# A change to a kernel

A Trainium2 kernel in raw Bass. Each change is traced through the code before it is run; then its result is given, and at the end why.

## The inputs

From the reference program:

~~~python
D_MODEL = 1024
BATCH = 1
SEQ = 512
DEPTH = 1
DEC_BATCH = 8
DEC_SEQ = 4
PAST_LEN = 4096
PAGE_SIZE = 128
D_MIX = D_MODEL
D_POOL = D_MIX // 2
D_CONV = D_MIX - D_POOL
POOL_WINDOWS = (2, 4, 8, 16)
N_POOL_GROUPS = len(POOL_WINDOWS)
POOL_GROUP = D_POOL // N_POOL_GROUPS
POOL_STATE = max(POOL_WINDOWS) - 1
N_CONV_HEADS = 8
CONV_W = 3
CONV_STATE = CONV_W - 1
D_IN = D_POOL + 3 * D_CONV
N_EXPERTS = 32
TOP_K = 4
D_FF = D_MODEL
SWIGLU_LIMIT = 7.0
SWIGLU_ALPHA = 1.702
MOE_BLOCK = 128
EPS = 1e-5
kernel_name = "hybrid_pool_shortconv_moe_adaln_step"
_drawn_inputs = setup_inputs
def setup_inputs(seed: int = 0) -> dict:
    key = jax.random.key(seed)
    ks = jax.random.split(key, 26)
    f32 = jnp.float32
    nrm = lambda k, shape, s: (jax.random.normal(k, shape, f32) * s)
    L = DEPTH
    return {
        "x_prompt": nrm(ks[0], (BATCH, SEQ, D_MODEL), 1.0),
        "x_sample": nrm(ks[1], (DEC_BATCH, DEC_SEQ, D_MODEL), 1.0),
        "state_pool": nrm(ks[2], (L, DEC_BATCH, POOL_STATE, D_POOL), 1.0),
        "state_conv": nrm(ks[3], (L, DEC_BATCH, CONV_STATE, D_CONV), 1.0),
        "c_prompt": nrm(ks[4], (BATCH, D_MODEL), 1.0),
        "c_sample": nrm(ks[5], (DEC_BATCH, D_MODEL), 1.0),
        "norm1": 1.0 + nrm(ks[6], (L, D_MODEL), 0.02),
        "norm2": 1.0 + nrm(ks[7], (L, D_MODEL), 0.02),
        "w_ada": nrm(ks[8], (L, D_MODEL, 6 * D_MODEL), 0.5 * D_MODEL ** -0.5),
        "b_ada": nrm(ks[9], (L, 6 * D_MODEL), 0.02),
        "w_in": nrm(ks[10], (L, D_MODEL, D_IN), D_MODEL ** -0.5),
        "w_pool": nrm(ks[11], (L, N_POOL_GROUPS, POOL_GROUP, POOL_GROUP), POOL_GROUP ** -0.5),
        "pool_scale": 1.0 + nrm(ks[12], (L, D_POOL), 0.1),
        "w_conv": nrm(ks[13], (L, CONV_W, D_CONV), CONV_W ** -0.5),
        "w_out": nrm(ks[14], (L, D_MIX, D_MODEL), D_MIX ** -0.5),
        "w_router": nrm(ks[15], (L, D_MODEL, N_EXPERTS), D_MODEL ** -0.5),
        "b_router": nrm(ks[16], (L, N_EXPERTS), 0.01),
        "w_gate": nrm(ks[17], (L, N_EXPERTS, D_MODEL, D_FF), D_MODEL ** -0.5),
        "b_gate": nrm(ks[18], (L, N_EXPERTS, D_FF), 0.02),
        "w_up": nrm(ks[19], (L, N_EXPERTS, D_MODEL, D_FF), D_MODEL ** -0.5),
        "b_up": nrm(ks[20], (L, N_EXPERTS, D_FF), 0.02),
        "w_down": nrm(ks[21], (L, N_EXPERTS, D_FF, D_MODEL), D_FF ** -0.5),
        "b_down": nrm(ks[22], (L, N_EXPERTS, D_MODEL), 0.02),
        "final_norm": 1.0 + nrm(ks[23], (D_MODEL,), 0.02),
    }
def setup_inputs(seed=0):
    import zlib
    import numpy as np
    out = dict(_drawn_inputs(seed))
    spreads = {}
    factors = {'norm2': 3.49,
     'b_router': 5.018,
     'b_gate': 8.0,
     'b_up': 8.0,
     'b_down': 28.159,
     'final_norm': 8.446}
    for name, (base, spread) in spreads.items():
        noise = np.random.default_rng([zlib.crc32(name.encode()), seed]).standard_normal(out[name].shape)
        drawn = base * np.exp(spread * noise) if base else spread * noise
        out[name] = __import__('jax').numpy.asarray(drawn.astype(out[name].dtype))
    for name, factor in factors.items():
        out[name] = (out[name] * factor).astype(out[name].dtype)
    return out
~~~

## The kernel

This version passes the check below. Parts that the changes do not touch are left out, as marked.

~~~python
from contextlib import ExitStack
import concourse.bass as bass
from concourse import mybir
ALU = mybir.AluOpType
ACT = mybir.ActivationFunctionType
AX = mybir.AxisListType
F32 = mybir.dt.float32
F32R = mybir.dt.float32r
BF16 = mybir.dt.bfloat16
I32 = mybir.dt.int32
U32 = mybir.dt.uint32
P = 128
D = 1024
KT = D // P
SEQ = 512
DEC_B, DEC_T = 8, 4
NS = DEC_B * DEC_T
PT = SEQ // P
TT = PT + 1
NTOK = SEQ + NS
NC = 1 + DEC_B
DP = 512
GR = DP // P
WINDOWS = (2, 4, 8, 16)
PAST = 15
CPAST = 2
E = 32
TOPK = 4
LIMIT = 7.0
ALPHA = 1.702
EPS = 1e-5
HALF = 512
CW = 256
ADA_CH = 6 * D // CW
IN_CH = 4 * DP // CW
OUT_CH = D // CW
DENSE_CH = ADA_CH + IN_CH + OUT_CH
# ... lines 38 to 44 stand in the diff
QW = D // Q
PARTS = 6
SH1, SC1, G1, SH2, SC2, G2 = range(PARTS)
CPAD = P // Q
ROWS = TOPK * NTOK
SKIP = 1 << 20
EXTRA = -(-NTOK // P) - 1
def hybrid_step(nc, x_prompt, x_sample, state_pool, state_conv, c_prompt, c_sample, norm1, norm2,
                w_ada, b_ada, w_in, w_pool, pool_scale, w_conv, w_out, w_router, b_router,
                w_gate, b_gate, w_up, b_up, w_down, b_down, final_norm,
                y_prompt, y_sample, new_pool_prompt, new_conv_prompt, new_pool_sample, new_conv_sample):
    h2_dram = nc.dram_tensor("h2_rows", (NTOK, D), F32).ap()
    y_dram = nc.dram_tensor("expert_rows", (ROWS, D), F32).ap()
    top = ExitStack()
    with top:
        def sem(name):
            return top.enter_context(nc.semaphore(name))
        def keep(name, shape, dt=F32):
            return top.enter_context(nc.sbuf_tensor(name, shape, dt))
        psum = [top.enter_context(nc.psum_tensor(f"acc{i}", [P, 2, HALF], F32)) for i in range(4)]
        acc_g, acc_u, acc_y, tp = psum
        raw = [keep(f"raw{s}", [P, SLOT_F]) for s in range(SLOTS)]
        x_sb = keep("x_sb", [P, TT, D])
        mod = keep("mod", [P, PARTS * QW])
        bias_t = [keep(f"bias_{m}", [2 * E, D], F32R) for m in ("gate", "up", "down")]
        ident = keep("ident", [P, P])
        iota_m = keep("iota_m", [P, P])
        p_col = keep("p_col", [P, 1])
        rank_m = keep("rank_m", [P, TT, E + 1])
        cnt = keep("cnt", [P, E])
        start = keep("start", [P, E])
        skip = keep("skip", [P, E + 1])
        y_row = keep("y_row", [P, E])
        slot_f = keep("slot_f", [P, TT, TOPK])
        slot_i = keep("slot_i", [P, TT, TOPK], U32)
        gates = keep("gates", [P, TT, TOPK])
        tok_bf = keep("tok_bf", [P, TT, 2], BF16)
        expert_id2 = keep("expert_id2", [2 * E, E + 1])
        pmod = keep("pmod", [2 * E, 1])
        n_ov_i = keep("n_ov_i", [P, 1], I32)
        ov_expert = keep("ov_expert", [P, MAX_OV])
        ov_expert_i = keep("ov_expert_i", [P, MAX_OV], I32)
        ov_base = keep("ov_base", [P, MAX_OV])
        sel_p = keep("sel_p", [P, Q, P])
        sel_s = keep("sel_s", [P, Q, NS])
        ss = keep("ss", [P, TT])
        rstd = keep("rstd", [P, TT])
        eps_c = keep("eps_c", [P, 1])
        raw_loaded = [sem(f"raw_loaded{s}") for s in range(SLOTS)]
        part = ExitStack()
        def sb(name, shape, dt=F32):
            return part.enter_context(nc.sbuf_tensor(name, shape, dt))
        c_sg = sb("c_sg", [P, KT, NC])
        c_act = sb("c_act", [P, KT, CPAD])
        n1_rows = sb("n1_rows", [P, QW])
        n2_rows = sb("n2_rows", [P, QW])
        junk = sb("junk", [P, D])
        h_row = [sb(f"h_row{i}", [P, D]) for i in range(2)]
        h_t = sb("h_t", [P, KT, NTOK])
        mix_t = h_t
        uext = sb("uext", [P, GR, PAST + SEQ])
        uext_s = sb("uext_s", [P, GR, DEC_B, PAST + DEC_T])
        vext = sb("vext", [P, GR, CPAST + SEQ])
        vext_s = sb("vext_s", [P, GR, DEC_B, CPAST + DEC_T])
        gate_b = sb("gate_b", [P, GR, NTOK])
        gate_c = sb("gate_c", [P, GR, NTOK])
        pooled = sb("pooled", [P, GR, NTOK])
        conv = h_t[:, GR:2 * GR, :]
        wsum = [sb(f"wsum{i}", [P, PAST + SEQ]) for i in range(2)]
        g1_bc = sb("g1_bc", [P, D])
        c_rows = g1_bc[0:NC, :]
        g1_bc_s = sb("g1_bc_s", [NS, D])
        a2_bc = sb("a2_bc", [P, 2, D])
        a2_bc_s = gate_c[0:NS, :, :].rearrange("p g n -> p (g n)")[:, 0:2 * D].rearrange("p (a n) -> p a n", a=2)
        b_raw = [a2_bc[0:2 * E, 0, :], a2_bc[0:2 * E, 1, :], junk[0:2 * E, :]]
        par = sb("par", [P, 4 * GR])
        par_rows = sb("par_rows", [4 * GR, P])
        wpool_sb = sb("wpool_sb", [P, GR, P])
        wr_sb = sb("wr_sb", [P, KT, E])
        br_bc = sb("br_bc", [P, E])
# ... lines 125 to 223 left out
        def expert_src(kind, e, c):
            w = {"g": w_gate, "u": w_up, "d": w_down}[kind]
            rows = w[0].rearrange("e (c k p) n -> e c p k n", k=KC, p=P)
            return rows[e, c] if isinstance(e, int) else rows[bass.ds(e, 1), c].rearrange("a p k n -> (a p) k n")
        FIRST_STREAM = [("g", 0, c) for c in range(MCH)] + [("u", 0, c) for c in range(MCH)]
# ... lines 229 to 234 left out
        def _(sp):
# ... lines 236 to 244 left out
            def first(n):
# ... lines 246 to 249 left out
            for n in range(SLOTS - OUT_CH):
                first(n)
# ... lines 252 to 255 left out
            for n in range(SLOTS - OUT_CH, SLOTS):
                first(n)
# ... lines 258 to 262 left out
            def step(ins):
                step.n += 1
                ins.then_inc(pool_step, 1)
                pool.wait_ge(pool_step, step.n)
# ... lines 267 to 443 left out
        def _(dve):
            def step(ins):
                step.n += 1
                ins.then_inc(dve_step, 1)
                dve.wait_ge(dve_step, step.n)
# ... lines 449 to 451 left out
            dve.tensor_tensor(c_act[:, :, 0:NC], c_ps, c_sg[:, :, :], ALU.mult).then_inc(c_ready, 1)
            dve.wait_ge(rows_loaded, 16 * 3 * Q)
            def add_ada(p):
                dve.wait_ge(ada_done, ADA_AT[p] + 1)
                v = mod[:, p * QW:(p + 1) * QW]
                dve.tensor_tensor(v, v, modp, ALU.add).then_inc(ada_added, 1)
            def scale_rows(p, norm):
                dve.wait_ge(ada_added, ADA_AT[p] + 1)
                v = mod[:, p * QW:(p + 1) * QW]
                dve.scalar_tensor_tensor(out=v, in0=v, scalar=1.0, in1=norm[:, :], op0=ALU.add,
                                         op1=ALU.mult).then_inc(scale_ready, 1)
            def normalise(t, scale_, shift_, base):
# ... lines 464 to 469 left out
                step(dve.scalar_tensor_tensor(out=h, in0=x_sb[0:r, t, :], scalar=rstd[0:r, t:t + 1],
                                              in1=scale_, op0=ALU.mult, op1=ALU.mult))
                dve.tensor_tensor(h, h, shift_, ALU.add).then_inc(h_ready, 1)
# ... lines 473 to 483 left out
            def windows(src_, n, ext, buf):
                cur, w, i = src_, 1, 0
                while w < n:
                    o = buf[i % 2]
                    step(dve.tensor_tensor(o[..., 2 * w - 1:ext], cur[..., 2 * w - 1:ext],
                                           cur[..., w - 1:ext - w], ALU.add))
# ... lines 490 to 493 left out
            for g, w in enumerate(WINDOWS):
                dve.wait_ge(z_evac, g + 1)
                s = windows(uext[:, g, :], w, PAST + SEQ, [wsum[0][:, :], wsum[1][:, :]])
                step(dve.scalar_tensor_tensor(out=pooled[:, g, w - 1:SEQ], in0=s[:, PAST + w - 1:PAST + SEQ],
                                              scalar=1.0 / w, in1=uext[:, g, PAST + w - 1:PAST + SEQ],
                                              op0=ALU.mult, op1=ALU.subtract))
                step(dve.tensor_tensor(s[:, PAST:PAST + w - 1], s[:, PAST:PAST + w - 1], inv_n[:, 0:w - 1], ALU.mult))
# ... lines 501 to 508 left out
            for g in range(GR):
# ... lines 510 to 512 left out
                dve.tensor_tensor(vext[:, g, CPAST:CPAST + SEQ], zp[f % 4], gate_c[:, g, 0:SEQ], ALU.mult)\
# ... lines 514 to 517 left out
            def taps(v, y, b, g, ready):
                n = y.shape[-1]
                tap = [par[:, (1 + j) * GR + g:(1 + j) * GR + g + 1] for j in range(3)]
                step(dve.tensor_scalar(y, v[..., 0:n], tap[0], None, ALU.mult))
                step(dve.scalar_tensor_tensor(out=y, in0=v[..., 1:1 + n], scalar=tap[1], in1=y,
                                              op0=ALU.mult, op1=ALU.add))
                step(dve.scalar_tensor_tensor(out=y, in0=v[..., 2:2 + n], scalar=tap[2], in1=y,
                                              op0=ALU.mult, op1=ALU.add))
                if b is not None:
                    dve.tensor_tensor(y, y, b, ALU.mult).then_inc(ready, 1)
# ... lines 528 to 534 left out
            for g in range(GR):
                dve.tensor_tensor(vext_s[:, g, :, CPAST:CPAST + DEC_T],
                                  zs[:, 2 * GR + g, :].rearrange("p (s t) -> p s t", t=DEC_T),
                                  gate_c[:, g, SEQ:NTOK].rearrange("p (s t) -> p s t", t=DEC_T),
                                  ALU.mult).then_inc(v_ready, 1)
            bufs = [b[:, 0:DEC_B * (PAST + DEC_T)].rearrange("p (s r) -> p s r", s=DEC_B) for b in wsum]
            for g, w in enumerate(WINDOWS):
                s = windows(uext_s[:, g, :, :], w, PAST + DEC_T, bufs)
                dve.scalar_tensor_tensor(out=pooled[:, g, SEQ:NTOK].rearrange("p (s t) -> p s t", t=DEC_T),
                                         in0=s[:, :, PAST:PAST + DEC_T], scalar=1.0 / w,
                                         in1=uext_s[:, g, :, PAST:PAST + DEC_T],
                                         op0=ALU.mult, op1=ALU.subtract).then_inc(pooled_s_ready, 1)
# ... lines 547 to 552 left out
            def best(t, src_):
                r = norm_rows(t)
                step(dve.tensor_tensor(logit[0:r, t, :], src_, br_bc[0:r, :], ALU.add))
# ... lines 556 to 560 left out
                with nc.allow_low_precision("zeros and ones are exact"):
                    step(dve.tensor_reduce(mask_bf[0:r, t, :], onehot[0:r, t, :, :].rearrange("p k e -> p e k"),
                                           AX.X, ALU.add))
            dve.wait_ge(tp_free, TP["s2"] + 1)
            for t in range(TT):
# ... lines 566 to 573 left out
                step(dve.tensor_tensor(h, m, g1, ALU.mult))
                dve.tensor_tensor(x_sb[0:r, t, :], x_sb[0:r, t, :], h, ALU.add).then_inc(x1_ready, 1)
# ... lines 576 to 596 left out
            step(dve.scalar_tensor_tensor(out=slot_e[:, :, :], in0=rank_ps, scalar=1.0, in1=mask_bf[:, :, :],
                                          op0=ALU.add, op1=ALU.mult))
            step(dve.tensor_scalar(rank_m[:, :, 0:E], slot_e[:, :, :], -1.0, None, ALU.add))
            step(dve.tensor_copy(cnt[:, :], cnt_ps))
            incl, nb, ov_incl = [t_[:, :] for t_ in small]
            step(dve.tensor_tensor_scan(incl, ones_e[:, :], cnt[:, :], 0.0, ALU.mult, ALU.add))
            step(dve.tensor_tensor(start[:, :], incl, cnt[:, :], ALU.subtract))
            step(dve.tensor_scalar(skip[:, 0:E], cnt[:, :], p_col[:, 0:1], float(SKIP), ALU.is_le, ALU.mult))
            step(dve.memset(skip[:, E:E + 1], float(SKIP)))
            step(dve.scalar_tensor_tensor(out=y_row[:, :], in0=start[:, :], scalar=p_col[:, 0:1], in1=skip[:, 0:E],
                                          op0=ALU.add, op1=ALU.add))
            step(dve.tensor_tensor(slot_e[:, :, :], rank_ps, start[:, :].unsqueeze(1).to_broadcast([P, TT, E]),
                                   ALU.add))
            step(dve.tensor_tensor(pick, onehot, slot_e[:, :, :].unsqueeze(2).to_broadcast([P, TT, TOPK, E]),
                                   ALU.mult))
            step(dve.tensor_reduce(slot_f[:, :, :], pick, AX.X, ALU.add))
            step(dve.tensor_copy(slot_i[:, :, :], slot_f[:, :, :]))
            step(dve.tensor_scalar(nb, cnt[:, :], float(P), None, ALU.is_gt))
            for k in range(2, EXTRA + 1):
                step(dve.scalar_tensor_tensor(out=nb, in0=cnt[:, :], scalar=float(k * P), in1=nb,
                                              op0=ALU.is_gt, op1=ALU.add))
            step(dve.tensor_tensor_scan(ov_incl, ones_e[:, :], nb, 0.0, ALU.mult, ALU.add))
# ... lines 619 to 621 left out
            step(dve.tensor_reduce(ov_expert[:, :], ov_cmp, AX.X, ALU.add))
            step(dve.tensor_scalar(ov_expert[:, :], ov_expert[:, :], float(E - 1), None, ALU.min))
            step(dve.tensor_copy(ov_expert_i[:, :], ov_expert[:, :]))
            step(dve.tensor_tensor(ov_cmp, ov_cmp, nb.unsqueeze(1).to_broadcast([P, MAX_OV, E]), ALU.mult))
            step(dve.tensor_reduce(ov_base[:, :], ov_cmp, AX.X, ALU.add))
            step(dve.tensor_tensor(ov_base[:, :], iota_j[:, :], ov_base[:, :], ALU.subtract))
            step(dve.tensor_scalar(ov_base[:, :], ov_base[:, :], 1.0, float(P), ALU.add, ALU.mult))
            dve.wait_ge(exp_done, 1)
            step(dve.tensor_reduce(e_sum[:, :], gates[:, :, :], AX.X, ALU.add))
            step(dve.reciprocal(e_sum[:, :], e_sum[:, :]))
            step(dve.tensor_tensor(gates[:, :, :], gates[:, :, :],
                                   e_sum[:, :].unsqueeze(2).to_broadcast([P, TT, TOPK]), ALU.mult))
# ... lines 634 to 766 left out
            take("s2_s")
            spread(True, SH2, tp).then_inc(tp_full, 1)
            mix(3)
            transposes("h2", 2, TT)
            router(2)
            pe.wait_ge(pm_ready, 2 * GR)
            pe.wait_ge(conv_s_ready, GR)
            mix(4)
            transposes("h3", 3, TT)
            router(3)
            transposes("h4", 4, TT)
            router(4)
            pe.wait_ge(mask_ready, 1)
            for t in range(TT):
                pe.matmul(rank_ps[:, t, :], tri[:, :], mask_bf[:, t, :], start=True, stop=(t == 0))
                for b in range(t):
                    pe.matmul(rank_ps[:, t, :], ones_bf[:, :], mask_bf[:, b, :], start=False, stop=(b == t - 1))
            for t in range(TT):
                mm = pe.matmul(cnt_ps, ones_bf[:, :], mask_bf[:, t, :], start=(t == 0), stop=(t == TT - 1))
            mm.then_inc(rank_done, 1)
            take("so0")
            for g in range(GR):
                pe.transpose(tp[0:PAST, 0, g * P:(g + 1) * P], uext[:, g, SEQ:SEQ + PAST], ident[:, :])
            for g in range(GR):
                mm = pe.transpose(tp[0:CPAST, 1, g * P:(g + 1) * P], vext[:, g, SEQ:SEQ + CPAST], ident[:, :])
            mm.then_inc(tp_full, 1)
            pe.wait_ge(new_packed, 4)
            take("so1")
            for g in range(GR):
                pe.transpose(tp[0:NS, 0, g * P:(g + 1) * P], u_new[:, g, :], ident[:, :])
            for g in range(GR):
                mm = pe.transpose(tp[0:DEC_B * CPAST, 1, g * P:(g + 1) * P], v_new[:, g, :], ident[:, :])
            mm.then_inc(tp_full, 1)
        part.close()
        NCH = 3 * MCH
        TOTAL = E * NCH
        def pos(i, c):
            if isinstance(i, int) and i == 0:
                return c
            if isinstance(i, int) and i == E:
                return NCH * E - MCH + c - 2 * MCH
            return i * NCH + (c - MCH)
        def ring(i, c, n):
            return (pos(i, c) if isinstance(i, int) else pos(1, c)) % n
        assert NCH % SLOTS == 0 and NCH % SPLIT == 0
        def loaded_value(i, c):
            if isinstance(i, int):
                return 16 * ((DENSE_CH + pos(i, c)) // SLOTS + 1)
            base = (DENSE_CH + pos(1, c)) // SLOTS + 1
            return (i - 1) * (16 * NCH // SLOTS) + 16 * base
        with ExitStack() as experts:
            def sb(name, shape, dt=F32):
                return experts.enter_context(nc.sbuf_tensor(name, shape, dt))
            w_hi = [sb(f"w_hi{s}", [P, SLOT_F], F32R) for s in range(SPLIT)]
            w_lo = [sb(f"w_lo{s}", [P, SLOT_F], F32R) for s in range(SPLIT)]
            rows = sb("rows", [P, D])
            ht_hi = sb("ht_hi", [P, KT, P], F32R)
            ht_lo = sb("ht_lo", [P, KT, P], F32R)
            at_hi = sb("at_hi", [P, KT, P], F32R)
            at_lo = sb("at_lo", [P, KT, P], F32R)
            g_sb = sb("g_sb", [P, D])
            s_sb = sb("s_sb", [P, D])
            u_sb = sb("u_sb", [P, D])
            a_sb = sb("a_sb", [P, D])
            y_sb = sb("y_sb", [P, D])
            member = sb("member", [P, TT, P], BF16)
            row_id = sb("row_id", [P, 1], U32)
            y_idx = sb("y_idx", [P, 1], U32)
            sel_gu = sb("sel_gu", [2 * E, P], F32R)
            sel_d = sb("sel_d", [2 * E, P], F32R)
            hi_ready = sem("hi_ready")
            lo_ready = sem("lo_ready")
            mm_done = sem("mm_done")
            member_ready = sem("member_ready")
            id_done = sem("id_done")
            id_ready = sem("id_ready")
            row_gathered = sem("row_gathered")
            row_tp = sem("row_tp")
            ht_hi_ready = sem("ht_hi_ready")
            ht_lo_ready = sem("ht_lo_ready")
            g_clipped = sem("g_clipped")
            sig_done = sem("sig_done")
            u_clipped = sem("u_clipped")
            glu_done = sem("glu_done")
            act_ready = sem("act_ready")
            act_tp = sem("act_tp")
            at_hi_ready = sem("at_hi_ready")
            at_lo_ready = sem("at_lo_ready")
            sel_gu_ready = sem("sel_gu_ready")
            sel_d_ready = sem("sel_d_ready")
            y_idx_ready = sem("y_idx_ready")
            y_copied = sem("y_copied")
            rows_filled = sem("rows_filled")
            y_stored = sem("y_stored")
            flat = lambda t: t[:, :, :].rearrange("p b n -> p (b n)")
            tp_flat, g_ps, u_ps, y_ps = flat(tp), flat(acc_g), flat(acc_u), flat(acc_y)
            block2 = experts.enter_context(nc.Block())
            @block2.sync
            def _(sp):
                def load(i, c):
                    n = pos(i, c)
                    s = ring(i, c, SLOTS)
                    kind = "gud"[c // MCH]
                    sp.wait_ge(lo_ready, n - (SLOTS - 1))
                    sp.dma_start(raw[s][:, :].rearrange("p (k n) -> p k n", k=KC),
                                 expert_src(kind, i - (kind == "d"), c % MCH)).then_inc(raw_loaded[s], 16)
                for c in range(SLOTS, 2 * MCH):
                    load(0, c)
                with sp.Fori(1, E) as i:
                    for c in range(NCH):
                        load(i, c)
                for c in range(2 * MCH, NCH):
                    load(E, c)
            @block2.gpsimd
            def _(pool):
                pool.memset(rows[:, :], 0.0).then_inc(rows_filled, 1)
                pool.wait_ge(rows_filled, 1)
                def gather(e):
                    pool.wait_ge(id_ready, e + 1)
                    if not isinstance(e, int):
                        pool.wait_ge(row_tp, e)
                        pool.nop(nofuse=True)
                    pool.indirect_dma_start(rows[:, :], None, h2_dram,
                                            bass.IndirectOffsetOnAxis(ap=row_id[:, 0:1], axis=0),
                                            bounds_check=NTOK - 1, oob_is_err=False).then_inc(row_gathered, 16)
                def scatter(e):
                    pool.wait_ge(y_copied, e + 1)
                    pool.wait_ge(y_idx_ready, e + 1)
                    if not isinstance(e, int):
                        pool.nop(nofuse=True)
# ... lines 897 to 909 stand in the diff
                    n = pos(i, c)
                    act.wait_ge(raw_loaded[ring(i, c, SLOTS)], loaded_value(i, c))
                    if not isinstance(n, int) or n >= SPLIT:
                        act.wait_ge(mm_done, n - (SPLIT - 1))
                    act.activation(w_hi[ring(i, c, SPLIT)][:, :], raw[ring(i, c, SLOTS)][:, :], ACT.Copy)\
                        .then_inc(hi_ready, 1)
                def y_out(e):
                    act.wait_ge(mm_done, pos(e + 2, 0) if not (isinstance(e, int) and e >= E - 2) else
                                NCH * (e + 2) - MCH if e == E - 2 else TOTAL)
                    if not (isinstance(e, int) and e == 0):
                        act.wait_ge(y_stored, 16 * e)
                    act.activation(y_sb[:, :], y_ps, ACT.Copy).then_inc(y_copied, 1)
                    col = y_row[:, e:e + 1] if isinstance(e, int) else y_row[:, bass.ds(e, 1)]
                    act.activation(y_idx[:, :], col, ACT.Copy).then_inc(y_idx_ready, 1)
                def turn_hi(e):
                    act.wait_ge(row_tp, e + 1)
                    act.activation(flat(ht_hi), tp_flat, ACT.Copy).then_inc(ht_hi_ready, 1)
                def act_hi(e):
                    act.wait_ge(act_tp, e + 1)
                    act.activation(flat(at_hi), tp_flat, ACT.Copy).then_inc(at_hi_ready, 1)
# ... lines 930 to 964 stand in the diff
                    dve.wait_ge(hi_ready, pos(i, c) + 1)
                    s = ring(i, c, SPLIT)
                    dve.tensor_tensor(w_lo[s][:, :], raw[ring(i, c, SLOTS)][:, :], w_hi[s][:, :].bitcast(F32),
                                      ALU.subtract).then_inc(lo_ready, 1)
                def members(e):
                    if not (isinstance(e, int) and e == 0):
                        dve.wait_ge(id_done, e)
                    col = rank_m[:, :, e:e + 1] if isinstance(e, int) else rank_m[:, :, bass.ds(e, 1)]
                    dve.tensor_tensor(member[:, :, :], iota_m[:, :].unsqueeze(1).to_broadcast([P, TT, P]),
                                      col.to_broadcast([P, TT, P]), ALU.is_equal).then_inc(member_ready, 1)
                def ids(e):
                    dve.wait_ge(id_done, e + 1)
                    if not (isinstance(e, int) and e == 0):
                        dve.wait_ge(row_gathered, 16 * e)
                    col = skip[:, e:e + 1] if isinstance(e, int) else skip[:, bass.ds(e, 1)]
                    dve.scalar_tensor_tensor(out=row_id[:, :], in0=y_ps[:, 0:1], scalar=y_ps[:, 1:2], in1=col,
                                             op0=ALU.add, op1=ALU.add).then_inc(id_ready, 1)
                def select(out_, e, done):
                    col = expert_id2[:, e:e + 1] if isinstance(e, int) else expert_id2[:, bass.ds(e, 1)]
                    dve.tensor_scalar(out_[:, :], col.to_broadcast([2 * E, P]), pmod[:, 0:1], None, ALU.is_equal)\
                        .then_inc(done, 1)
                def turn_lo(e):
                    dve.wait_ge(ht_hi_ready, e + 1)
                    dve.tensor_tensor(flat(ht_lo), tp_flat, flat(ht_hi).bitcast(F32), ALU.subtract)\
                        .then_inc(ht_lo_ready, 1)
                def act_lo(e):
                    dve.wait_ge(at_hi_ready, e + 1)
# ... lines 992 to 1043 stand in the diff
                    pe.wait_ge(member_ready, e + 1)
                    for t in range(TT):
                        mm = pe.matmul(y_ps[:, 0:2], member[:, t, :], tok_bf[:, t, :], start=(t == 0),
                                       stop=(t == TT - 1))
                    mm.then_inc(id_done, 1)
                def turn(src_, done):
                    for k in range(KT):
                        mm = pe.transpose(tp_flat[:, k * P:(k + 1) * P], src_[:, k * P:(k + 1) * P], ident[:, :])
                    mm.then_inc(done, 1)
                def turn_rows(e):
                    pe.wait_ge(row_gathered, 16 * (e + 1))
                    turn(rows, row_tp)
                def bias(out_, sel, table):
                    for h in range(2):
                        pe.matmul(out_[:, h * HALF:(h + 1) * HALF], sel[:, :], table[:, h * HALF:(h + 1) * HALF],
                                  start=True, stop=False)
                def product(i, c, x_hi, x_lo, out_):
                    pe.wait_ge(lo_ready, pos(i, c) + 1)
                    s = ring(i, c, SPLIT)
                    wh = w_hi[s][:, :].rearrange("p (k h n) -> p k h n", k=KC, h=2)
                    wl = w_lo[s][:, :].rearrange("p (k h n) -> p k h n", k=KC, h=2)
                    for kk in range(KC):
                        k = (c % MCH) * KC + kk
                        for x, w in ((x_hi, wh), (x_hi, wl), (x_lo, wh)):
                            for h in range(2):
                                mm = pe.matmul(out_[:, h * HALF:(h + 1) * HALF], x[:, k, :], w[:, kk, h, :],
                                               start=False, stop=(k == KT - 1 and x is x_lo))
                    mm.then_inc(mm_done, 1)
                def gate_up(i):
                    first = isinstance(i, int) and i == 0
                    pe.wait_ge(ht_lo_ready, i + 1)
                    pe.wait_ge(sel_gu_ready, i + 1)
                    if not first:
                        pe.wait_ge(g_clipped, i)
                    bias(g_ps, sel_gu, bias_t[0])
                    for c in range(0, MCH):
                        product(i, c, ht_hi, ht_lo, g_ps)
                    if not first:
                        pe.wait_ge(act_ready, i)
                        turn(a_sb, act_tp)
                    if not (isinstance(i, int) and i < 2):
                        pe.wait_ge(y_copied, i - 1)
                    row_ids(i + 1)
                    if not first:
                        pe.wait_ge(u_clipped, i)
                    bias(u_ps, sel_gu, bias_t[1])
                    for c in range(MCH, 2 * MCH):
                        product(i, c, ht_hi, ht_lo, u_ps)
                def down(i, last):
                    pe.wait_ge(at_lo_ready, i)
                    pe.wait_ge(sel_d_ready, i)
                    pe.wait_ge(id_ready, i + 2 if not last else E + 1)
                    bias(y_ps, sel_d, bias_t[2])
                    for c in range(2 * MCH, NCH):
                        product(i, c, at_hi, at_lo, y_ps)
                        if c == 2 * MCH + 1 and not last:
                            turn_rows(i + 1)
                row_ids(0)
                turn_rows(0)
                gate_up(0)
                pe.wait_ge(ht_lo_ready, 1)
                pe.wait_ge(id_ready, 2)
                turn_rows(1)
                gate_up(1)
                down(1, False)
                with pe.Fori(2, E) as i:
                    gate_up(i)
                    down(i, False)
                pe.wait_ge(ht_lo_ready, E + 1)
                pe.wait_ge(act_ready, E)
                turn(a_sb, act_tp)
                pe.wait_ge(y_copied, E - 1)
                down(E, True)
        LOADS = (DENSE_CH + TOTAL) // SLOTS
        with ExitStack() as extra:
            def sb(name, shape, dt=F32):
                return extra.enter_context(nc.sbuf_tensor(name, shape, dt))
            rows = sb("ov_rows", [P, D])
            ht = sb("ov_ht", [P, D])
            at_ = sb("ov_at", [P, D])
            g_sb = sb("ov_g", [P, D])
            s_sb = sb("ov_s", [P, D])
            u_sb = sb("ov_u", [P, D])
# ... lines 1127 to 1149 left out
            def blocks(eng, body):
                n = eng.value_load(n_ov_i[0:1, 0:1], min_val=0, max_val=MAX_OV)
                with eng.Fori(0, MAX_OV) as j:
                    with eng.If(j < n):
                        body(j)
                        eng.wait_ge(ov_done, 16 * j + 16)
                        eng.nop(nofuse=True)
# ... lines 1157 to 1159 left out
            def _(sp):
                def body(j):
                    e = sp.value_load(ov_expert_i[0:1, bass.ds(j, 1)], min_val=0, max_val=E - 1)
                    for c in range(NCH):
                        if c >= SLOTS:
                            sp.wait_ge(ov_mm, NCH * j + (c - SLOTS + 1))
                        sp.dma_start(raw[c % SLOTS][:, :].rearrange("p (k n) -> p k n", k=KC),
                                     expert_src("gud"[c // MCH], e, c % MCH)).then_inc(raw_loaded[c % SLOTS], 16)
                blocks(sp, body)
            @block3.gpsimd
            def _(pool):
                pool.memset(rows[:, :], 0.0).then_inc(ov_cleared, 1)
                pool.wait_ge(ov_cleared, 1)
                def body(j):
                    pool.wait_ge(ov_id, j + 1)
                    pool.nop(nofuse=True)
# ... lines 1176 to 1179 left out
                    pool.nop(nofuse=True)
# ... lines 1181 to 1185 left out
            def _(act):
                def body(j):
# ... lines 1188 to 1190 left out
                    act.activation(s_sb[:, :], g_sb[:, :], ACT.Sigmoid, scale=ALPHA).then_inc(ov_sig, 1)
                    act.wait_ge(ov_act_tp, j + 1)
                    act.activation(at_[:, :], tp_flat, ACT.Copy).then_inc(ov_at, 1)
                    act.wait_ge(ov_mm, NCH * j + NCH)
# ... lines 1195 to 1197 left out
            def _(dve):
                CHAIN = 7
                def body(j):
                    k = 0
                    def step(ins):
                        nonlocal k
                        k += 1
                        ins.then_inc(ov_chain, 1)
                        dve.wait_ge(ov_chain, CHAIN * j + k)
# ... lines 1207 to 1211 left out
                    step(dve.tensor_tensor(row_rank[:, :], p_col[:, :], ov_base[:, bass.ds(j, 1)], ALU.add))
                    step(dve.tensor_scalar(past_end[:, :], cnt[:, bass.ds(e, 1)], row_rank[:, 0:1], float(SKIP),
                                           ALU.is_le, ALU.mult))
                    step(dve.scalar_tensor_tensor(out=y_idx[:, :], in0=start[:, bass.ds(e, 1)],
                                                  scalar=row_rank[:, 0:1], in1=past_end[:, :],
                                                  op0=ALU.add, op1=ALU.add))
# ... lines 1218 to 1220 left out
                    dve.scalar_tensor_tensor(out=row_id[:, :], in0=y_ps[:, 0:1], scalar=y_ps[:, 1:2],
                                             in1=past_end[:, :], op0=ALU.add, op1=ALU.add).then_inc(ov_id, 1)
                    dve.wait_ge(ov_mm, NCH * j + MCH)
                    dve.tensor_scalar(g_sb[:, :], g_ps, LIMIT, None, ALU.min).then_inc(ov_g, 1)
                    dve.wait_ge(ov_mm, NCH * j + 2 * MCH)
                    step(dve.tensor_scalar(u_sb[:, :], u_ps, LIMIT, -LIMIT, ALU.min, ALU.max))
                    dve.wait_ge(ov_sig, j + 1)
                    step(dve.tensor_tensor(g_sb[:, :], g_sb[:, :], s_sb[:, :], ALU.mult))
                    dve.scalar_tensor_tensor(out=u_sb[:, :], in0=u_sb[:, :], scalar=1.0, in1=g_sb[:, :],
                                             op0=ALU.add, op1=ALU.mult).then_inc(ov_act, 1)
# ... lines 1231 to 1233 left out
            def _(pe):
                def body(j):
# ... lines 1236 to 1245 left out
                    for c in range(NCH):
                        m = c // MCH
                        out_, x = (g_ps, u_ps, y_ps)[m], (ht, ht, at_)[m]
                        if c == 2 * MCH:
                            pe.wait_ge(ov_act, j + 1)
                            for k in range(KT):
                                mm = pe.transpose(tp_flat[:, k * P:(k + 1) * P], u_sb[:, k * P:(k + 1) * P],
# ... lines 1253 to 1255 left out
                        if c % MCH == 0:
# ... lines 1257 to 1259 left out
                        pe.wait_ge(raw_loaded[c % SLOTS],
                                   j * (16 * NCH // SLOTS) + 16 * (LOADS + c // SLOTS + 1))
                        w = raw[c % SLOTS][:, :].rearrange("p (k h n) -> p k h n", k=KC, h=2)
                        for kk in range(KC):
                            k = (c % MCH) * KC + kk
# ... lines 1265 to 1269 left out
        with ExitStack() as final:
# ... lines 1271 to 1309 left out
            def _(pe):
                for sel_, r, out_ in ((sel_p, P, g_ps), (sel_s, NS, u_ps)):
# ... lines 1312 to 1316 left out
            def _(dve):
                def step(ins):
                    step.n += 1
                    ins.then_inc(fin_step, 1)
                    dve.wait_ge(fin_step, step.n)
# ... lines 1322 to 1325 left out
                for t in range(TT):
# ... lines 1327 to 1330 left out
                    for k in range(TOPK):
                        dve.wait_ge(picked_in[t % 2][k], 16 * (t // 2 + 1))
                        y, g = picked[t % 2][k][0:r, :], gates[0:r, t, k:k + 1]
                        ins = (dve.tensor_scalar(f, y, g, None, ALU.mult) if k == 0 else
                               dve.scalar_tensor_tensor(out=f, in0=y, scalar=g, in1=f, op0=ALU.mult, op1=ALU.add))
# ... lines 1336 to 1339 left out
                    step(dve.tensor_tensor(f, f, (g_ps if t < PT else u_ps)[0:r, :], ALU.mult))
                    dve.tensor_tensor(x_sb[0:r, t, :], x_sb[0:r, t, :], f, ALU.add).then_inc(x2_ready, 1)
# ... lines 1342 to 1345 left out
                    dve.scalar_tensor_tensor(out=out_sb[t % 2][0:r, :], in0=x_sb[0:r, t, :],
                                             scalar=fin_rstd[0:r, t:t + 1], in1=fn_bc[0:r, :],
                                             op0=ALU.mult, op1=ALU.mult).then_inc(out_ready, 1)
# ... lines 1349 to 1379 left out
~~~

## The check

Each version is built for the chip and then run in the instruction-level simulator with its race detector on. The run must end, and the outputs must be finite and agree with the reference within bounds. A version can fail by a data race, a semaphore race, a deadlock, NaN or inf, wrong values, a read of memory that it has not written, or a refusal by the build. The simulator fills memory that was never written with NaN and refuses most reads of bytes that still belong to an earlier tile.

## Change 1, to the kernel above

~~~diff
--- before.py
+++ after.py
@@ -38,7 +38,7 @@
 SLOTS = 6
 KC = 2
 MCH = KT // KC
-SPLIT = 3
+SPLIT = 4
 SLOT_F = KC * D
 MAX_OV = TOPK * NTOK // P - 1
 Q = 4
@@ -897,13 +897,28 @@
                     pool.indirect_dma_start(y_dram, bass.IndirectOffsetOnAxis(ap=y_idx[:, 0:1], axis=0),
                                             y_sb[:, :], None, bounds_check=ROWS - 1, oob_is_err=False)\
                         .then_inc(y_stored, 16)
-                for e in range(3):
-                    gather(e)
-                with pool.Fori(3, E + 1) as e:
-                    scatter(e - 3)
-                    gather(e)
+                def gate(e):
+                    pool.wait_ge(sig_done, e + 1)
+                    pool.tensor_tensor(g_sb[:, :], g_sb[:, :], s_sb[:, :], ALU.mult).then_inc(glu_done, 1)
+                    pool.wait_ge(glu_done, e + 1)
+                    pool.wait_ge(u_clipped, e + 1)
+                    if not (isinstance(e, int) and e == 0):
+                        pool.wait_ge(act_tp, e)
+                    pool.scalar_tensor_tensor(out=a_sb[:, :], in0=u_sb[:, :], scalar=1.0, in1=g_sb[:, :],
+                                              op0=ALU.add, op1=ALU.mult).then_inc(act_ready, 1)
+                def step(i):
+                    if not (isinstance(i, int) and i < 2):
+                        scatter(i - 2)
+                    gather(i + 1)
+                    gate(i)
+                gather(0)
+                step(0)
+                step(1)
+                with pool.Fori(2, E) as i:
+                    step(i)
                 scatter(E - 2)
                 scatter(E - 1)
+                pool.wait_ge(y_stored, 16 * E)
             @block2.scalar
             def _(act):
                 def hi(i, c):
@@ -930,35 +945,37 @@
                 def sigmoid(e):
                     act.wait_ge(g_clipped, e + 1)
                     act.activation(s_sb[:, :], g_sb[:, :], ACT.Sigmoid, scale=ALPHA).then_inc(sig_done, 1)
-                def step(i):
+                def step(i, last=False):
                     first = isinstance(i, int) and i == 0
-                    for c in range(6):
+                    hi(i, 3)
+                    if not (isinstance(i, int) and i < 2):
+                        y_out(i - 2)
+                    for c in range(4, 8):
                         hi(i, c)
-                        if c == 1 and not (isinstance(i, int) and i < 2):
-                            y_out(i - 2)
                     if not first:
                         act_hi(i - 1)
-                    hi(i, 6)
                     sigmoid(i)
-                    hi(i, 7)
                     if not first:
                         for c in range(8, NCH):
                             hi(i, c)
+                    lead = 2 * MCH if last else 0
+                    hi(i + 1, lead)
+                    hi(i + 1, lead + 1)
                     turn_hi(i + 1)
+                    hi(i + 1, lead + 2)
+                for c in range(3):
+                    hi(0, c)
                 turn_hi(0)
                 step(0)
                 step(1)
                 step(2)
-                with act.Fori(3, E) as i:
+                with act.Fori(3, E - 1) as i:
                     step(i)
-                hi(E, 8)
-                hi(E, 9)
+                step(E - 1, last=True)
+                hi(E, NCH - 1)
                 y_out(E - 2)
                 act_hi(E - 1)
-                hi(E, 10)
-                hi(E, 11)
                 y_out(E - 1)
-                act.wait_ge(y_stored, 16 * E)
             @block2.vector
             def _(dve):
                 def lo(i, c):
@@ -992,52 +1009,47 @@
                     dve.tensor_tensor(flat(at_lo), tp_flat, flat(at_hi).bitcast(F32), ALU.subtract)\
                         .then_inc(at_lo_ready, 1)
                     select(sel_d, e, sel_d_ready)
-                def step(i):
+                def step(i, last=False):
                     first = isinstance(i, int) and i == 0
-                    lo(i, 0)
+                    lo(i, 3)
                     members(i + 1)
-                    for c in range(1, 6):
+                    for c in range(4, 7):
                         lo(i, c)
-                    if not first:
-                        act_lo(i - 1)
                     dve.wait_ge(mm_done, pos(i, 3) + 1)
                     if not first:
                         dve.wait_ge(glu_done, i)
                     dve.tensor_scalar(g_sb[:, :], g_ps, LIMIT, None, ALU.min).then_inc(g_clipped, 1)
                     ids(i + 1)
-                    lo(i, 6)
                     lo(i, 7)
                     if not first:
+                        act_lo(i - 1)
                         lo(i, 8)
                         lo(i, 9)
+                        lo(i, 10)
                     dve.wait_ge(mm_done, pos(i, 7) + 1)
                     if not first:
                         dve.wait_ge(act_ready, i)
                     dve.tensor_scalar(u_sb[:, :], u_ps, LIMIT, -LIMIT, ALU.min, ALU.max).then_inc(u_clipped, 1)
                     if not first:
-                        lo(i, 10)
-                    dve.wait_ge(sig_done, i + 1)
-                    dve.tensor_tensor(g_sb[:, :], g_sb[:, :], s_sb[:, :], ALU.mult).then_inc(glu_done, 1)
+                        lo(i, 11)
                     select(sel_gu, i + 1, sel_gu_ready)
-                    dve.wait_ge(glu_done, i + 1)
-                    dve.wait_ge(u_clipped, i + 1)
-                    dve.scalar_tensor_tensor(out=a_sb[:, :], in0=u_sb[:, :], scalar=1.0, in1=g_sb[:, :],
-                                             op0=ALU.add, op1=ALU.mult).then_inc(act_ready, 1)
-                    if not first:
-                        lo(i, 11)
+                    lead = 2 * MCH if last else 0
+                    lo(i + 1, lead)
+                    lo(i + 1, lead + 1)
                     turn_lo(i + 1)
+                    lo(i + 1, lead + 2)
                 members(0)
+                for c in range(3):
+                    lo(0, c)
                 select(sel_gu, 0, sel_gu_ready)
                 ids(0)
                 turn_lo(0)
                 step(0)
-                with dve.Fori(1, E) as i:
+                with dve.Fori(1, E - 1) as i:
                     step(i)
-                lo(E, 8)
-                lo(E, 9)
+                step(E - 1, last=True)
                 act_lo(E - 1)
-                lo(E, 10)
-                lo(E, 11)
+                lo(E, NCH - 1)
             @block2.tensor
             def _(pe):
                 def row_ids(e):
~~~

### Trace

1. The hunks in order.
   - `SPLIT` 3→4: two more 8 KiB buffers, `w_hi[3]` and `w_lo[3]`; the ring indices and the `mm_done` distance move.
   - Pool: the `g_sb*s_sb` product and the `a_sb` instruction come from Vector, with `sig_done`, `glu_done`, `u_clipped`, `act_ready`; the `act_tp` wait is new. `scatter`, `gather` and `gate` are grouped into `step`. A final `y_stored` wait is added.
   - Scalar: `hi` now runs three chunks into the next index; `y_out`, `act_hi`, `turn_hi` move; the last trip is peeled.
   - Vector: the same lead of three for `lo`; `act_lo` moves after the `g_sb` clip; two gating instructions are removed; the last trip is peeled.

2. Space in the expert phase. Kept: `raw` 48 KiB, `x_sb` 20, `mod` 6, `bias_t` 12, and about 5 of small tensors. Expert tensors: 64 for the splits, 4 for `rows`, 16 for the four turned operands, 20 for `g/s/u/a/y`, about 2.3 for `member` and the selectors. The sum is near 198 KiB, against about 208 KiB usable by the Trainium skill's SBUF page. It fits with more than 5 KiB left.

3. Do the rings hold with four buffers? `NCH` is 12, so 12 % 4 = 0 and the dynamic ring `(8 + c) % 4` matches every trip. The order is 0,1,2 before the steps, then step 0 gives 3..7 and 8,9,10. Step 1 gives 11..15, 16..19 and 20,21,22. Step 31 ends with `pos(32,8..10)` = 380..382, and the tail gives 383. Reuse of `w_hi` needs chunk n−4 finished, and `act.wait_ge(mm_done, n - (SPLIT - 1))` asks for n−3 completed products. `lo` inherits that through `hi_ready`. `raw` reuse still waits for `lo_ready` ≥ n−5.

4. Does the start deadlock? `hi(0,0..2)` needs only loads. `members(0)`, `row_ids(0)`, `ids(0)`, `gather(0)`, `turn_rows(0)`, `turn_hi(0)`, `turn_lo(0)` follow in turn. Products 0..3 need `lo(0,3)`, first in step 0. Vector clips at `mm_done` 4; `row_ids(1)` has `member_ready` 2, so `ids(1)` proceeds. `lo(0,7)` precedes the wait for 8. `hi(1,0)` and `hi(1,1)` need 5 and 6. `turn_hi(1)` needs `row_tp` 2, which comes after `gather(1)` with `id_ready` 2. Nothing cycles.

5. A middle trip, i = 2. `turn_rows(2)` comes after product 17, and chunks 18 and 19 are split before Vector reaches `turn_lo(2)`. `hi` 22 needs `mm_done` 19, and `hi` 23 needs 20. `y_out(0)` needs 20, which `down(1)` gives. Tensor then waits `act_ready` 2, given by `gate(1)`, and `y_copied` 1. Pool does `scatter(0)`, then `gather(3)` on `id_ready` 4, which needs `row_ids(3)`. That row computation waits only for `gate(1)`, already earlier on Pool. No cycle.

6. The end. Tensor waits `y_copied` 31; Scalar runs `hi` 383 (needs 380), then `y_out(30)` (needs 380 and `y_stored` 480, from `scatter(29)` in Pool step 31). Then `act_hi(31)`, `act_lo(31)`, `lo` 383, the final products, `y_out(31)` with `scatter(30)` already possible. `pool.wait_ge(y_stored, 16 * E)` is met by 32 scatters. The run ends.

7. Gathers keep their order. `gather(1)` and `gather(2)` with integer arguments have no `row_tp` wait, but `id_ready` e+1 follows `row_ids(e)`, which Tensor issues after `turn_rows(e-1)`. The Trainium skill says matmuls complete in program order, so `rows` is already read. Dynamic gathers wait for `row_tp`.

8. The operands of `gate` are all fp32 tensors in SBUF, so the ban on PSUM for this engine is not touched. The dependent pair on Pool has `pool.wait_ge(glu_done, e + 1)` between. The Trainium skill lists an elementwise two-input op on GpSimd; it does not say whether the scalar-tensor-tensor form is taken there. That remains an open risk.

9. The moved instructions' buffers, one by one.
   - `s_sb`: `sigmoid(i)` waits for `g_clipped` i+1, and that clip waits for `glu_done` i, so the product's read is over.
   - `a_sb`: `pool.wait_ge(act_tp, e)` covers the previous transpose's read.
   - `u_sb`: `dve.wait_ge(act_ready, i)` precedes the next clip, covering the Pool read.

10. `g_sb` is read twice on Pool: by the product that increments `glu_done`, and afterwards as `in1=g_sb[:, :]` of the instruction that increments `act_ready`. Vector overwrites it after `dve.wait_ge(mm_done, pos(i, 3) + 1)` and `dve.wait_ge(glu_done, i)`. Is the second read finished then? `glu_done` i reports only the product of trip i−1. Before the change the second reader stood on Vector itself, ahead of the next clip in the same in-order queue. There the clip's waits led back to increments of later Vector instructions, which covered that read; that cover went with the move.

11. Could another chain cover it at i = 1? The clip needs `mm_done` 12 and `glu_done` 1. Tensor's `gate_up(1)` completes products 8..11 before `pe.wait_ge(act_ready, i)`, so 12 does not imply `act_ready` 1. Its earlier waits are `ht_lo_ready` 2, `sel_gu_ready` 2, `g_clipped` 1 and, in the products, `lo_ready` 9 to 12. `ht_lo_ready` 2 leads back to `gather(1)`, which Pool issues before `gate(0)`. `lo` 12..14 lead to `mm_done` and, through the loads, to earlier `lo_ready`. Vector's wait for `act_ready` 1 comes later, before the `u_sb` clip. No chain exists from the `a_sb` instruction of `gate(0)` to the clip of step 1.

12. Does a later trip gain one? At i, `turn_lo(i)` leads to `gather(i)`, in Pool step i−1 ahead of `gate(i-1)`. `y_out(i-2)` needs `y_stored` up to `scatter(i-3)`, also ahead of it. `down(i-1)` needs `at_lo_ready` i−1, which concerns `gate(i-2)`. `members(i+1)` needs `id_done` i+1, from `row_ids(i)`, issued after `act_ready` i−1 only. Every trip from 1 to 31 has the gap.

13. Weighing. Rings, space and progress close. What remains is a write-after-read on all of `g_sb` between Vector and Pool. In ordinary timing Tensor's work probably separates the two, so values may well be right, but no semaphore orders them, and a detector that follows semaphores should report it at step 1. A refusal of the Pool instruction is a smaller possibility. The forecast is a data race on `g_sb`.

Verdict before the run: it fails with a data race (chance of passing: 10 in 100).

### Result

The version was refused by the build.

~~~text
ValueError: I-1853: Engine Pool is invalid for TensorScalarPtr instruction. Must be DVE. A scalar_tensor_tensor runs only on the Vector engine (DVE), and the compiler refuses the program. Use nc.vector.scalar_tensor_tensor
  line 880, in hybrid_step: @block2.gpsimd
  line 915, in _: step(0)
  line 913, in step: gate(i)
  line 907, in gate: pool.scalar_tensor_tensor(out=a_sb[:, :], in0=u_sb[:, :], scalar=1.0, in1=g_sb[:, :],
~~~

## Trying a fix

The build refuses `pool.scalar_tensor_tensor` in `gate`, reached from `step(0)`: TensorScalarPtr must run on DVE. Change 1 moved the `a_sb` instruction from Vector to Pool; step 8 left that form open. No other printed Pool line uses it. To keep gating on Pool, the repair needs an accepted form: `(u_sb + 1) * g_sb` equals `u_sb * g_sb + g_sb`, two `tensor_tensor` instructions with a wait between. `glu_done` can count both products, `g_sb * s_sb` to 2e+1 and `u_sb * g_sb` to 2e+2. The refusal also hides the gap of steps 10 to 12: the clip waits for `glu_done` i, while `g_sb` is read until `act_ready` i. The clip must wait for `act_ready` i, which also removes the only outside wait on `glu_done`.

~~~diff
--- before.py
+++ after.py
@@ -901,10 +901,11 @@
                     pool.wait_ge(sig_done, e + 1)
                     pool.tensor_tensor(g_sb[:, :], g_sb[:, :], s_sb[:, :], ALU.mult).then_inc(glu_done, 1)
-                    pool.wait_ge(glu_done, e + 1)
+                    pool.wait_ge(glu_done, 2 * e + 1)
                     pool.wait_ge(u_clipped, e + 1)
                     if not (isinstance(e, int) and e == 0):
                         pool.wait_ge(act_tp, e)
-                    pool.scalar_tensor_tensor(out=a_sb[:, :], in0=u_sb[:, :], scalar=1.0, in1=g_sb[:, :],
-                                              op0=ALU.add, op1=ALU.mult).then_inc(act_ready, 1)
+                    pool.tensor_tensor(a_sb[:, :], u_sb[:, :], g_sb[:, :], ALU.mult).then_inc(glu_done, 1)
+                    pool.wait_ge(glu_done, 2 * e + 2)
+                    pool.tensor_tensor(a_sb[:, :], a_sb[:, :], g_sb[:, :], ALU.add).then_inc(act_ready, 1)
                 def step(i):
                     if not (isinstance(i, int) and i < 2):
@@ -1018,5 +1019,5 @@
                     dve.wait_ge(mm_done, pos(i, 3) + 1)
                     if not first:
-                        dve.wait_ge(glu_done, i)
+                        dve.wait_ge(act_ready, i)
                     dve.tensor_scalar(g_sb[:, :], g_ps, LIMIT, None, ALU.min).then_inc(g_clipped, 1)
                     ids(i + 1)
~~~

Pool keeps the gating with `tensor_tensor` only, each dependent pair separated by a `glu_done` wait. The clip now follows the last read of `g_sb`. `gate(i-1)` needs `sig_done` i, `u_clipped` i and `act_tp` i-1, all from earlier trips, so the stronger wait closes no cycle. No tensor is added. The product is rounded differently, by about one fp32 rounding of `g_sb`. A further race hidden by the refusal is the remaining risk, and a small one. Chance of passing: 85 in 100.

The patched version passed the check.

The run confirms that the build accepts the two `tensor_tensor` instructions and that the check finds no race or wrong value; the patched version was not run on a chip. The patch cures the fault. It gives up overlap between the `g_sb` clip and the previous trip's `a_sb` instructions, and one fused instruction. The later `act_ready` i wait before the `u_sb` clip is now redundant. The result can differ by several fp32 roundings of `g_sb`, not about one, since `u_sb` reaches 7 in size. The hunks were not tested alone.

## Why change 1 failed

The rule that decides is the message's own: the fused scalar-tensor-tensor form belongs to the Vector engine, whatever the shapes or waits. Before the change the operation stood on `dve`, and that placement kept it legal. For `g_sb`, read from the code and not shown by a run, the rule is that an overwrite must be ordered after the last read; before the change the waits ahead of the clip led back to Vector instructions issued after that read.

On a chip. The build refuses this version, so no program exists and nothing reaches a chip.

The trace in hindsight. Step 8 asked the right question and left it open: it checked dtype, memory and waits, then ended with "That remains an open risk." Step 13 ranked it as "a smaller possibility" below the race. That order was wrong, since an engine rule is tested while the program is built, before any access can race. The printed code gave a warning: the other printed `scalar_tensor_tensor` instructions stand on `dve`, those in the overflow and final phases included. That is no proof; the rule itself comes from the message.

Steps 10 to 12 hold by the printed waits as a second, later fault. No run showed it: the build stopped first, and the patched version already has the stronger wait. Step 5 has a slip: it says that the row computation "waits only for `gate(1)`", yet `pe.wait_ge(y_copied, i - 1)` and `pe.wait_ge(member_ready, e + 1)` also stand before it. That changes no finding.

To carry over. When a change moves an instruction to another engine, settle first whether that engine accepts that exact instruction form, because a refusal comes before any race; `scalar_tensor_tensor` is for Vector only. Then check that each overwrite of what the moved instruction reads is still ordered after that read, by a wait on it or through a chain of waits, as with `g_sb`.
